# Batched QK^T kernel: heads spread over partition groups, with 64-row by 32-column matmul tiles, whole-batch transposes and reworked loads, staging and stores

A Trainium2 kernel in Tile, reviewed for correctness before it was run.

## The reference

~~~python
import numpy as np
def setup_inputs():
    batch, heads, seq, dim = 8, 8, 512, 64
    return {
        "q": np.random.randn(batch, heads, seq, dim).astype(np.float32),
        "k": np.random.randn(batch, heads, seq, dim).astype(np.float32),
    }
def reference(q: np.ndarray, k: np.ndarray) -> np.ndarray:
    scale = 1.0 / np.sqrt(q.shape[-1])
    return (np.einsum('bhqd,bhkd->bhqk', q, k) * scale).astype(np.float32)
import numpy as _np_drawn
_drawn = setup_inputs
def setup_inputs():
    _np_drawn.random.seed(56809997)
    return _drawn()
~~~

## The kernel before

This version passed the check below.

~~~python
from contextlib import ExitStack
import concourse.bass as bass
import concourse.tile as tile
from concourse import bass_utils, mybir
from concourse._compat import with_exitstack
from concourse.masks import make_identity
@with_exitstack
def kernel_body(
    ctx: ExitStack,
    tc: tile.TileContext,
    q: bass.AP,
    k: bass.AP,
    out: bass.AP,
):
    nc = tc.nc
    B, H, S, D = q.shape
    scale = 1.0 / (D ** 0.5)
    P = 128
    J = S // P
    PAIRS = H // 2
    f32 = mybir.dt.float32
    bf16 = mybir.dt.bfloat16
    q_r = q.rearrange("b h (p j) d -> b p h (j d)", j=J)
    k_r = k.rearrange("b h (p j) d -> b p h (j d)", j=J)
    out_r = out.rearrange("b h (p j) k -> b p h (j k)", j=J)
    consts = ctx.enter_context(tc.tile_pool(name="consts", bufs=1))
    raw_pool = ctx.enter_context(tc.tile_pool(name="raw", bufs=3))
    bf_pool = ctx.enter_context(tc.tile_pool(name="bf", bufs=3))
    t_pool = ctx.enter_context(tc.tile_pool(name="t", bufs=3))
    out_pool = ctx.enter_context(tc.tile_pool(name="out", bufs=7))
    tpsum_pool = ctx.enter_context(tc.tile_pool(name="tpsum", bufs=1, space=bass.MemoryType.PSUM))
    psum_pool = ctx.enter_context(tc.tile_pool(name="psum", bufs=3, space=bass.MemoryType.PSUM))
    raws = {}
    def load(b):
        qf = raw_pool.tile([P, H, J * D], f32, name="qf")
        kf = raw_pool.tile([P, H, J * D], f32, name="kf")
        step = 2 if b == 0 else H
        for h in range(0, H, step):
            nc.sync.dma_start(out=qf[:, h:h + step, :], in_=q_r[b, :, h:h + step, :])
            nc.sync.dma_start(out=kf[:, h:h + step, :], in_=k_r[b, :, h:h + step, :])
        raws[b] = (qf, kf)
    load(0)
    identity = consts.tile([P, P], dtype=bf16)
    make_identity(nc, identity)
    load(1)
    n_evac = 0
    def evacuate(dst, src):
        nonlocal n_evac
        if n_evac % 2 == 0:
            nc.scalar.mul(out=dst, in_=src, mul=scale)
        else:
            nc.vector.tensor_scalar(out=dst, in0=src, scalar1=scale, scalar2=None,
                                    op0=mybir.AluOpType.mult)
        n_evac += 1
    for b in range(B):
        qf, kf = raws.pop(b)
        for g in range(PAIRS):
            if g == PAIRS // 2 and b + 2 < B:
                load(b + 2)
            qb = bf_pool.tile([P, J, 2, D], bf16, name="qb")
            kb = bf_pool.tile([P, J, 2, D], bf16, name="kb")
            first = b == 0 and g == 0
            for slab, dst, copy in (
                (qf, qb, nc.scalar.copy if first else nc.gpsimd.tensor_copy),
                (kf, kb, nc.vector.tensor_copy if first else nc.gpsimd.tensor_copy),
            ):
                copy(out=dst.rearrange("p j h d -> p h j d"),
                     in_=slab[:, 2 * g:2 * g + 2, :].rearrange("p h (j d) -> p h j d", j=J))
            qT = t_pool.tile([P, J, P], bf16, name="qT")
            kT = t_pool.tile([P, P, J], bf16, name="kT")
            tq = tpsum_pool.tile([P, J, P], bf16, name="tq")
            tk = tpsum_pool.tile([P, J, P], bf16, name="tk")
            for slab, tp in ((qb, tq), (kb, tk)):
                for j in range(J):
                    nc.tensor.transpose(out=tp[:, j, :],
                                        in_=slab[:, j].rearrange("p h d -> p (h d)"),
                                        identity=identity)
            nc.scalar.copy(out=qT, in_=tq)
            nc.vector.tensor_copy(out=kT.rearrange("d p j -> d j p"), in_=tk)
            o = out_pool.tile([P, 2, J * S], f32, name="o")
            for i in range(0, J, 2):
                pss = [psum_pool.tile([P, 2, S], f32, name="ps") for _ in range(2)]
                for u in range(2):
                    for h in range(2):
                        rows = slice(h * D, (h + 1) * D)
                        nc.tensor.matmul(out=pss[h][:, u, :], lhsT=qT[rows, i + u, :],
                                         rhs=kT[rows].rearrange("d p j -> d (p j)"),
                                         start=True, stop=True,
                                         tile_position=(h * D, 0))
                for h in range(2):
                    evacuate(o[:, h, i * S:(i + 2) * S],
                             pss[h].rearrange("p u k -> p (u k)"))
            nc.sync.dma_start(out=out_r[b, :, 2 * g:2 * g + 2, :], in_=o)
_INS = ['q', 'k']
_OUTS = [((8, 8, 512, 512), 'float32')]
def kernel(**inputs):
    import numpy as _np
    import concourse.bacc as _bacc
    import concourse.tile as _tile
    from concourse import mybir as _mybir
    from concourse.bass_utils import run_bass_kernel_spmd as _run
    nc = _bacc.Bacc("TRN2", target_bir_lowering=False, num_devices=1)
    arrays, args = {}, []
    for name in _INS:
        a = _np.ascontiguousarray(inputs[name])
        if a.dtype.kind in "iu":
            a = a.astype(_np.int64)
        arrays[f"in_{name}_dram"] = a
        args.append(nc.dram_tensor(f"in_{name}_dram", a.shape, _mybir.dt.from_np(a.dtype), kind="ExternalInput").ap())
    for i, (shape, dtype) in enumerate(_OUTS):
        dt = _mybir.dt.from_np(_np.dtype(dtype))
        args.append(nc.dram_tensor(f"out_{i}_dram", shape, dt, kind="ExternalOutput").ap())
    with _tile.TileContext(nc) as tc:
        kernel_body(tc, *args)
    r = _run(nc, [arrays], core_ids=[0])
    got = tuple(r.results[0][f"out_{i}_dram"] for i in range(len(_OUTS)))
    return got[0]
~~~

## The change

The change processes a whole batch entry at once instead of one head pair at a time. Each partition holds sixteen consecutive sequence rows of one of four heads, with the other four heads along the free dimension, so loads move in 4 KiB runs and stores in 16 KiB runs. After a bf16 cast and PE transposes, each product is a K=64, M=32 matmul placed at a row half and a column quarter of the array, so eight heads can share the array. Evacuation alternates between ScalarE and VectorE with the scale folded in.

~~~diff
--- before.py
+++ after.py
@@ -15,30 +15,30 @@
     nc = tc.nc
     B, H, S, D = q.shape
     scale = 1.0 / (D ** 0.5)
     P = 128
-    J = S // P
-    PAIRS = H // 2
+    G = H // 2
+    M = P // G
+    R = S // M
+    JB = 8
     f32 = mybir.dt.float32
     bf16 = mybir.dt.bfloat16
-    q_r = q.rearrange("b h (p j) d -> b p h (j d)", j=J)
-    k_r = k.rearrange("b h (p j) d -> b p h (j d)", j=J)
-    out_r = out.rearrange("b h (p j) k -> b p h (j k)", j=J)
+    q_r = q.rearrange("b (x g) (m j) d -> b (g m) x (j d)", x=2, j=R)
+    k_r = k.rearrange("b (x g) (m j) d -> b (g m) x (j d)", x=2, j=R)
+    out_r = out.rearrange("b (x g) (m j) k -> b x (g m) j k", x=2, j=R)
     consts = ctx.enter_context(tc.tile_pool(name="consts", bufs=1))
     raw_pool = ctx.enter_context(tc.tile_pool(name="raw", bufs=3))
-    bf_pool = ctx.enter_context(tc.tile_pool(name="bf", bufs=3))
-    t_pool = ctx.enter_context(tc.tile_pool(name="t", bufs=3))
-    out_pool = ctx.enter_context(tc.tile_pool(name="out", bufs=7))
-    tpsum_pool = ctx.enter_context(tc.tile_pool(name="tpsum", bufs=1, space=bass.MemoryType.PSUM))
+    bf_pool = ctx.enter_context(tc.tile_pool(name="bf", bufs=2))
+    t_pool = ctx.enter_context(tc.tile_pool(name="t", bufs=2))
+    out_pool = ctx.enter_context(tc.tile_pool(name="out", bufs=6))
+    tpsum_pool = ctx.enter_context(tc.tile_pool(name="tpsum", bufs=2, space=bass.MemoryType.PSUM))
     psum_pool = ctx.enter_context(tc.tile_pool(name="psum", bufs=3, space=bass.MemoryType.PSUM))
     raws = {}
     def load(b):
-        qf = raw_pool.tile([P, H, J * D], f32, name="qf")
-        kf = raw_pool.tile([P, H, J * D], f32, name="kf")
-        step = 2 if b == 0 else H
-        for h in range(0, H, step):
-            nc.sync.dma_start(out=qf[:, h:h + step, :], in_=q_r[b, :, h:h + step, :])
-            nc.sync.dma_start(out=kf[:, h:h + step, :], in_=k_r[b, :, h:h + step, :])
+        qf = raw_pool.tile([P, 2, R * D], f32, name="qf")
+        kf = raw_pool.tile([P, 2, R * D], f32, name="kf")
+        nc.sync.dma_start(out=kf, in_=k_r[b])
+        nc.sync.dma_start(out=qf, in_=q_r[b])
         raws[b] = (qf, kf)
     load(0)
     identity = consts.tile([P, P], dtype=bf16)
     make_identity(nc, identity)
@@ -53,45 +53,48 @@
                                     op0=mybir.AluOpType.mult)
         n_evac += 1
     for b in range(B):
         qf, kf = raws.pop(b)
-        for g in range(PAIRS):
-            if g == PAIRS // 2 and b + 2 < B:
-                load(b + 2)
-            qb = bf_pool.tile([P, J, 2, D], bf16, name="qb")
-            kb = bf_pool.tile([P, J, 2, D], bf16, name="kb")
-            first = b == 0 and g == 0
-            for slab, dst, copy in (
-                (qf, qb, nc.scalar.copy if first else nc.gpsimd.tensor_copy),
-                (kf, kb, nc.vector.tensor_copy if first else nc.gpsimd.tensor_copy),
-            ):
-                copy(out=dst.rearrange("p j h d -> p h j d"),
-                     in_=slab[:, 2 * g:2 * g + 2, :].rearrange("p h (j d) -> p h j d", j=J))
-            qT = t_pool.tile([P, J, P], bf16, name="qT")
-            kT = t_pool.tile([P, P, J], bf16, name="kT")
-            tq = tpsum_pool.tile([P, J, P], bf16, name="tq")
-            tk = tpsum_pool.tile([P, J, P], bf16, name="tk")
-            for slab, tp in ((qb, tq), (kb, tk)):
-                for j in range(J):
-                    nc.tensor.transpose(out=tp[:, j, :],
-                                        in_=slab[:, j].rearrange("p h d -> p (h d)"),
-                                        identity=identity)
-            nc.scalar.copy(out=qT, in_=tq)
-            nc.vector.tensor_copy(out=kT.rearrange("d p j -> d j p"), in_=tk)
-            o = out_pool.tile([P, 2, J * S], f32, name="o")
-            for i in range(0, J, 2):
+        qb = bf_pool.tile([P, 2, R, D], bf16, name="qb")
+        kb = bf_pool.tile([P, 2, R, D], bf16, name="kb")
+        for x in range(2):
+            for slab, dst in ((kf, kb), (qf, qb)):
+                nc.gpsimd.tensor_copy(out=dst[:, x].rearrange("p j d -> p (j d)"), in_=slab[:, x])
+        qT = t_pool.tile([P, R, P], bf16, name="qT")
+        kT = t_pool.tile([P, P, R], bf16, name="kT")
+        for slab in (kb, qb):
+            for j0 in range(0, R, JB):
+                tp = tpsum_pool.tile([P, JB, P], bf16, name="tp")
+                for j in range(JB):
+                    for x in range(2):
+                        nc.tensor.transpose(out=tp[x * D:(x + 1) * D, j, :],
+                                            in_=slab[:, x, j0 + j, :], identity=identity)
+                if slab is kb:
+                    nc.vector.tensor_copy(out=kT[:, :, j0:j0 + JB],
+                                          in_=tp.rearrange("d j p -> d p j"))
+                else:
+                    nc.scalar.copy(out=qT[:, j0:j0 + JB, :], in_=tp)
+        kTg = kT.rearrange("d (g m) j -> d g (m j)", g=G)
+        for j0 in range(0, R, JB):
+            os = [out_pool.tile([P, JB, S], f32, name="o") for _ in range(2)]
+            for j in range(0, JB, 2):
                 pss = [psum_pool.tile([P, 2, S], f32, name="ps") for _ in range(2)]
                 for u in range(2):
-                    for h in range(2):
-                        rows = slice(h * D, (h + 1) * D)
-                        nc.tensor.matmul(out=pss[h][:, u, :], lhsT=qT[rows, i + u, :],
-                                         rhs=kT[rows].rearrange("d p j -> d (p j)"),
-                                         start=True, stop=True,
-                                         tile_position=(h * D, 0))
-                for h in range(2):
-                    evacuate(o[:, h, i * S:(i + 2) * S],
-                             pss[h].rearrange("p u k -> p (u k)"))
-            nc.sync.dma_start(out=out_r[b, :, 2 * g:2 * g + 2, :], in_=o)
+                    for g in range(G):
+                        cols = slice(g * M, (g + 1) * M)
+                        for x in range(2):
+                            rows = slice(x * D, (x + 1) * D)
+                            nc.tensor.matmul(out=pss[x][cols, u, :],
+                                             lhsT=qT[rows, j0 + j + u, cols],
+                                             rhs=kTg[rows, g, :],
+                                             start=True, stop=True,
+                                             tile_position=(x * D, g * M))
+                for x in range(2):
+                    evacuate(os[x][:, j:j + 2, :], pss[x])
+            for x in range(2):
+                nc.sync.dma_start(out=out_r[b, x, :, j0:j0 + JB, :], in_=os[x])
+            if j0 == 0 and b + 2 < B:
+                load(b + 2)
 _INS = ['q', 'k']
 _OUTS = [((8, 8, 512, 512), 'float32')]
 def kernel(**inputs):
     import numpy as _np
~~~

## The check

The check is the build for the chip, then a run in the instruction-level simulator with its race detector on. The run must end, and the outputs must be finite and agree with the reference within bounds. The ways it can end:

A. it passes
B. a data race: two accesses to the same memory (SBUF, PSUM or DRAM) that nothing orders, a PSUM bank conflict among them
C. a semaphore race: a wait that different increments can meet, or an increment or clear that is not ordered with a wait and can change what the wait sees
D. deadlock or hang: instructions wait on each other for ever, whether the build finds the cycle, the simulator stops, or the run times out
E. NaN or inf turns up in an output or on the way
F. wrong values: finite, but they differ from the reference by more than the check allows
G. a read of memory that was never written or still holds another tile's data, or an access out of bounds
H. the build refuses the kernel: no space, an operand or instruction that the hardware rules do not allow, or a check of the builder such as low-precision accumulation
I. the chip stops the program with an error

## The review, before the run

The sizes are G=4, M=32, R=16, JB=8.

**Layouts.** In `q_r`, the g stride is 32768 elements and the m stride is 1024. Since 32·1024 = 32768, `(g m)` merges into one partition dimension. In `out_r`, g is 262144 and m is 8192, which also merges. Partition p = g·32+m, slab x and row j therefore mean head x·4+g and sequence row m·16+j.

**Index trace.** The transpose gives `tp[x*64+d, j, p] = slab[p, x, j0+j, d]`. K is stored as `kT[d, p, j]`. The view `"d (g m) j -> d g (m j)"` has m stride 16 and j stride 1, so column m·16+j is the key index and `kTg[rows, g, :]` is 512 contiguous keys. The stationary operand `qT[rows, j0 + j + u, cols]` holds the 32 queries m·16+(j0+j+u) of the same head. The result lands in `pss[x][cols, u, :]`, then `os[x][:, j:j+2, :]`, then `out_r[b, x, :, j0:j0 + JB, :]`. All indices agree.

**PSUM space.** `tp` is 8·128·2 B = 2 KiB, one bank with two buffers. `ps` is two banks with three buffers. That totals exactly eight banks.

**SBUF space.** raw is 2·3·8 = 48 KiB, bf is 16, t is 16 and out is 6·16 = 96. With the identity this is just over 176 KiB per partition, which fits.

**PSUM banks and flags.** Each matmul writes all 512 columns of one bank in one 32-partition quadrant with `start=True, stop=True`. No group stays open, and the clear reaches only its own quadrant, as the Trainium skill's "PSUM — Partial Sum Buffer" page describes. The two row halves write different tiles, `pss[0]` and `pss[1]`, so two row tiles never share a bank. Different g share a bank but use different quadrants, which is allowed.

**Transposes.** Sixteen transposes fill one bank with 128-element aligned bf16 runs, an even count, and nothing accumulates. All 128 partitions are written before `tp` is read.

**Ordering and slots.** Tile derives the waits from its tiles. The two strided writes of `kT[:, :, j0:j0 + JB]` both overlap the later `kTg` reads. Two `ps` tiles are live at once out of three, and two `o` out of six. Four `tp` tiles per batch are written and drained in sequence through two slots. `load(b+2)` needs the raw slot of b−1, whose only readers are the GpSimd casts of b−1, issued earlier. No cycle of slots appears.

**Uninitialised reads.** The four GpSimd copies cover both x halves of `kb` and `qb`. Both j0 trips fill all sixteen rows of `kT` and `qT`. Four trips of j fill all eight rows of each `o`.

**Engine rules.** GpSimd touches only SBUF. ScalarE and VectorE read full 128-partition PSUM tiles, and bf16 reads are element-aligned. VectorE has one tensor input. The two-bank evacuation reads the same bytes as before.

**Numerics.** The bf16 cast, fp32 accumulation and scale are unchanged from the passing version.

**Least trusted place.** This is the PE placement. `tile_position=(x * D, g * M)` uses a 64×32 tile and reaches column 96. The position matches the operand and output start partitions, and "TensorE: Matmul & The Clock Gate" in the Trainium skill reports a full 4×4 grid working, so column 96 is usable. The transpose into `tp[x * D:(x + 1) * D, j, :]` passes no position and relies on the builder taking column 64 from the output's start partition. An M=64 tile at 64 is aligned, so a refusal is possible but unlikely.

Chances: A 0.87, B 0.02, C 0.01, D 0.02, E 0.005, F 0.02, G 0.01, H 0.04, I 0.005.

Forecast: A

## The result

The version passed the check. It also gave the right result on a Trainium2 chip.

## Why

No run with a part left out is shown. The explanation below comes from reading the code, and the check and the chip run confirm only the whole version.

**Where the tiles land.** The riskiest line is `tile_position=(x * D, g * M)`. Row 0 or 64 equals the start partition of `qT[rows, j0 + j + u, cols]` and `kTg[rows, g, :]`. Column 0, 32, 64 or 96 equals the start partition of `pss[x][cols, u, :]`. Because the position matches its operands and output, the build has no mismatch to refuse. Keeping the earlier column 0 while writing to `cols` would have broken that match (not run).

**Banks under concurrent tiles.** The two row halves write different tiles, `pss[0]` and `pss[1]`, and each `u` picks one 2 KiB bank inside its tile. Two row halves therefore never write one bank in the same tile lifetime. The four values of `g` share a bank but use four different quadrants. Each matmul is a complete product with `start=True, stop=True`, and its clear covers only its own quadrant, so it cannot disturb a neighbour. Giving both values of `x` columns of one bank would have put two row tiles into one bank and quadrant, which can collide on the chip where they overlap in time (not run).

**Reuse of PSUM.** `tp` takes one bank with two buffers and `ps` takes two banks with three buffers, which is exactly eight. A third `tp` buffer would not have fitted (not run). With three `ps` slots and pairs of tiles, the second tile of the second trip and both tiles of every later trip need the slot of an earlier tile. That slot's evacuation stands before the new matmuls in code order and depends on earlier matmuls and, for its `o` slot, on earlier stores, so no cycle forms. The same wait separates an `x = 0` use of a slot from a later `x = 1` use.

**Head and row bookkeeping.** Partition g·32+m holds sixteen rows of head x·4+g. Since 32 rows-groups of 16·64 elements make exactly one head of 32768 elements, `(g m)` has a single stride. The view `kT.rearrange("d (g m) j -> d g (m j)", g=G)` puts key m·16+j at column m·16+j, so the 512 columns are in natural order. Had K kept the `[P, R, P]` order that `qT` uses and been read as flat blocks of 512 columns, each block would mix keys of four heads: finite but wrong (not run). Per batch there are 2·4·2·4·2 = 128 matmuls of 32 queries each, or 4096 rows, which is eight heads of 512.

**Full coverage.** Two values of `x` for each slab fill `kb` and `qb`. Sixteen transposes fill each `tp`, the `x` halves covering partitions 0–63 and 64–127. Two `j0` trips fill all of `kT` and `qT`, and Tile orders both `kT` writes before the `kTg` reads.

**Raw slots.** From b = 1 on, `load(b + 2)` reuses the slot of batch b−1. Its only readers are that batch's GpSimd casts, which come earlier in code order. At b = 0 the third slot is still fresh.

**Numerics.** The scale is 1/8, a power of two, so multiplying by it adds no rounding in the normal range. The bf16 cast and fp32 accumulation match the version that passed before.

The evidence does not settle how the builder places the transposes that pass no position, whether the small matmuls really overlap, or whether the change is faster.

## On a chip

A simulator pass alone would leave open how the silicon treats packed tiles that write one PSUM bank at the same time; the Trainium skill's "PSUM — Partial Sum Buffer" page says the chip does not arbitrate when row tiles write one bank and quadrant together but raises an error or gives wrong sums. Here the chip run gave the right result, so no such fault showed in that run of this program, though it does not tell whether the tiles overlapped.

## The review in hindsight

The forecast was right. The deciding step was the bank argument, "The two row halves write different tiles, `pss[0]` and `pss[1]`, so two row tiles never share a bank", together with the index trace through `kT` and `kTg`. These closed the two faults that this change could most easily have introduced: a collision between packed tiles and a permuted key order.

The place it trusted least, the transposes without a position and the 64×32 tiles, was built and ran correctly. Two small gaps remain. "`load(b+2)` needs the raw slot of b−1" does not hold at b = 0, where the third slot is unused. The review also says that row tiles "never share a bank" without adding that a rotated slot serves both values of `x` over time, with the evacuation between them. Neither changes the outcome.

## What to carry to other kernels

When a change packs small matmuls into the array, write down for each one its row group, its column group, and the bank and quadrant of its output. Row tiles that may overlap must not write one bank and quadrant, while column tiles may share a bank in different quadrants. When partitions are regrouped over heads and rows, check that the merged dimension has a single stride, and follow one element from load through transpose, matmul and store to see that both operands' index orders agree with the output. Then count PSUM banks with padding, since a layout that uses all eight has no room for another buffer.
